# A change to a kernel

A Trainium2 kernel in raw Bass. Each change is traced through the code before it is run; then its result is given, and at the end why.

## The inputs

From the reference program:

~~~python
D_MODEL = 1024
BATCH = 1
SEQ = 256
DEPTH = 2
N_MIXERS = 2
N_SSM_LAYERS = (DEPTH + 1) // 2
N_ATTN_LAYERS = DEPTH // 2
RMS_EPS = 1e-6
SSM_GROUP = 16
SSM_GROUPS = D_MODEL // SSM_GROUP
SSM_STATE = 64
STEP_MIN = 1e-3
STEP_MAX = 1e-1
ATTN_HEAD_DIM = 64
ATTN_HEADS = D_MODEL // ATTN_HEAD_DIM
DILATED_GROUPS = ((128, 1), (512, 4), (2048, 16))
N_DIL_GROUPS = len(DILATED_GROUPS)
QKV_COLS = N_DIL_GROUPS * 3 * ATTN_HEADS * ATTN_HEAD_DIM
ATTN_BLOCK = 128
ROPE_THETA = 10000.0
PEER_HEADS = 8
PEER_N_KEYS = 128
PEER_N_EXPERTS = PEER_N_KEYS * PEER_N_KEYS
PEER_KEY_DIM = 256
PEER_HALF = PEER_KEY_DIM // 2
PEER_TOPK = 16
PEER_CHUNK = 128
kernel_name = "hybrid_s5_dilated_attn_peer"
_drawn_inputs = setup_inputs
def setup_inputs(seed: int = 0) -> dict:
    key = jax.random.key(seed)
    ks = jax.random.split(key, 20)
    f32 = jnp.float32
    nrm = jax.random.normal
    nA, nB = N_SSM_LAYERS, N_ATTN_LAYERS
    G, P, H = SSM_GROUPS, SSM_STATE, SSM_GROUP
    x = nrm(ks[0], (BATCH, SEQ, D_MODEL), f32)
    norm_mix = 1.0 + 0.02 * nrm(ks[1], (DEPTH, D_MODEL), f32)
    norm_ffn = 1.0 + 0.02 * nrm(ks[2], (DEPTH, D_MODEL), f32)
    norm_final = 1.0 + 0.02 * nrm(ks[3], (D_MODEL,), f32)
    s5_lam_re = -0.5 + 0.01 * nrm(ks[4], (nA, G, P), f32)
    s5_lam_im = jnp.pi * jnp.arange(P, dtype=f32) + 0.01 * nrm(ks[5], (nA, G, P), f32)
    s5_log_step = jax.random.uniform(ks[6], (nA, G), f32,
                                     minval=math.log(STEP_MIN), maxval=math.log(STEP_MAX))
    s5_b_re = nrm(ks[7], (nA, G, P, H), f32) * (2 * H) ** -0.5
    s5_b_im = nrm(ks[8], (nA, G, P, H), f32) * (2 * H) ** -0.5
    s5_c_re = nrm(ks[9], (nA, G, H, P), f32) * (2 * P) ** -0.5
    s5_c_im = nrm(ks[10], (nA, G, H, P), f32) * (2 * P) ** -0.5
    s5_d = nrm(ks[11], (nA, D_MODEL), f32)
    s5_w_glu = nrm(ks[12], (nA, D_MODEL, 2 * D_MODEL), f32) * D_MODEL ** -0.5
    attn_w_qkv = nrm(ks[13], (nB, D_MODEL, QKV_COLS), f32) * D_MODEL ** -0.5
    attn_w_o = nrm(ks[14], (nB, ATTN_HEADS * ATTN_HEAD_DIM, D_MODEL), f32) * (
        ATTN_HEADS * ATTN_HEAD_DIM) ** -0.5
    peer_w_q = nrm(ks[15], (DEPTH, D_MODEL, PEER_HEADS * PEER_KEY_DIM), f32) * D_MODEL ** -0.5
    peer_sub_keys = nrm(ks[16], (DEPTH, PEER_HEADS, 2, PEER_N_KEYS, PEER_HALF), f32) * PEER_HALF ** -0.5
    peer_u = nrm(ks[17], (DEPTH, PEER_N_EXPERTS, D_MODEL), f32) * D_MODEL ** -0.5
    peer_v = nrm(ks[18], (DEPTH, PEER_N_EXPERTS, D_MODEL), f32) * PEER_HEADS ** -0.5
    return {"x": x, "norm_mix": norm_mix, "norm_ffn": norm_ffn, "norm_final": norm_final,
            "s5_lam_re": s5_lam_re, "s5_lam_im": s5_lam_im, "s5_log_step": s5_log_step,
            "s5_b_re": s5_b_re, "s5_b_im": s5_b_im, "s5_c_re": s5_c_re, "s5_c_im": s5_c_im,
            "s5_d": s5_d, "s5_w_glu": s5_w_glu, "attn_w_qkv": attn_w_qkv, "attn_w_o": attn_w_o,
            "peer_w_q": peer_w_q, "peer_sub_keys": peer_sub_keys, "peer_u": peer_u,
            "peer_v": peer_v}
def setup_inputs(seed=0):
    import zlib
    import numpy as np
    out = dict(_drawn_inputs(seed))
    spreads = {}
    factors = {}
    for name, (base, spread) in spreads.items():
        noise = np.random.default_rng([zlib.crc32(name.encode()), seed]).standard_normal(out[name].shape)
        drawn = base * np.exp(spread * noise) if base else spread * noise
        out[name] = __import__('jax').numpy.asarray(drawn.astype(out[name].dtype))
    for name, factor in factors.items():
        out[name] = (out[name] * factor).astype(out[name].dtype)
    return out
~~~

## The kernel

This version passes the check below. Parts that the changes do not touch are left out, as marked.

~~~python
from collections import namedtuple
from contextlib import ExitStack
import numpy as np
import concourse.bass as bass
from concourse import mybir
F32 = mybir.dt.float32
U32 = mybir.dt.uint32
ALU = mybir.AluOpType
ACT = mybir.ActivationFunctionType
AX = mybir.AxisListType
P = 128
D = 1024
SEQ = 256
NC = SEQ // P
KT = D // P
EPS = 1e-6
GROUPS, STATE, GH = 64, 64, 16
PAIRS = GROUPS // 2
PPT = PAIRS // KT
ST = KT // 2
PPD = 2 * PPT
HALF = P // 2
HEADS, DH = 16, 64
DILATED = ((128, 1), (512, 4), (2048, 16))
NG = len(DILATED)
PH, NKEYS, TOPK = 8, 128, 16
# ... lines 27 to 31 left out
RING = 8
# ... lines 33 to 37 left out
BLOCK = 512
NH = HEADS // 2
# ... lines 40 to 42 left out
TWO_PI = 6.283185
HALF_PI = 1.5707963
ROUND = 12582912.0
# ... lines 46 to 48 left out
C_ID, C_RAMP, C_IOTA, C_COS, C_SIN, C_REP, C_ALL = 0, 128, 256, 272, 400, 528, 656
# ... lines 50 to 57 left out
def norm_event(layer, c, ffn):
    return 4 * layer + 2 * c + ffn
def build(nc, x, gains, lam, b_in, b_state, c_out, d_skip, w_glu, w_qkv, w_o, w_q, keys, experts, consts,
          masks, out):
    ctx = ExitStack()
    with ctx:
        def sb(name, shape, dt=F32):
            return ctx.enter_context(nc.sbuf_tensor(name, shape, dt))
        def sem(name):
            return ctx.enter_context(nc.semaphore(name))
        X = sb("X", [P, NC, D])
# ... lines 69 to 75 left out
        ringmem = sb("ringmem", [P, RING * 2 * D])
        area = sb("area", [P, A_WORDS])
# ... lines 78 to 86 left out
        S = sb("S", [P, 2, 2, TG])
        zs = sb("zs", [P, 5, PAIRS])
# ... lines 89 to 94 stand in the diff
        rden = sb("rden", [P, NC * HEADS])
        skip = sb("skip", [P, KT])
        ps = ctx.enter_context(nc.psum_tensor("ps", [P, 8, 512], F32))
        ident = con[:, C_ID:C_ID + P]
        ramp = con[:, C_RAMP:C_RAMP + P]
# ... lines 100 to 104 left out
        def view(t, at, *shape):
            n = int(np.prod(shape))
            v = t[:, at:at + n]
            if len(shape) == 2:
                v = v.rearrange("p (a b) -> p a b", a=shape[0])
            if len(shape) == 3:
                v = v.rearrange("p (a b c) -> p a b c", a=shape[0], b=shape[1])
            return v
        def spread(ap, axis, shape):
            return ap.unsqueeze(axis).to_broadcast(shape)
        def by_pair(t, m=0):
            return t[:, PPT * m:PPT * (m + 1), :].rearrange("p q (i a) -> p (q i) a", i=2)
        cosT = view(area, 0, ST * PPT, P)
        sinT = view(area, 2048, ST * PPT, P)
        WB = view(area, 4096, KT, 2, P)
        LB = view(area, 6144, KT, 2, P)
        CW = view(area, 8192, PAIRS, 2, 32)
        CL = view(area, 10240, PAIRS, 2, 32)
        T1, T2, T3, T4 = [view(area, 12288 + 512 * i, PPT, P) for i in range(4)]
        P1, P2, P3, P4 = [view(area, 13824 + 520 * i, PPD, HALF + 1) for i in range(4)]
        MG = [view(area, 14336 + 512 * i, PPD, HALF) for i in range(2)]
        mag, z0re, z0im, zmre, zmim = [zs[:, i, :] for i in range(5)]
        hflat = Hrep[:, :, :].rearrange("p j d -> p (j d)")
        ZR, ZI, Q1, Q2 = [view(hflat, 512 * i, PPT, P) for i in range(4)]
        SR, SI = [view(hflat, 2048 + 520 * i, PPD, HALF + 1) for i in range(2)]
        LA, LC = [view(hflat, 3088 + 256 * i, 2, P) for i in range(2)]
# ... lines 131 to 145 stand in the diff
        qs = sb("qs", [P, 512])
        def top_k_places(small, big):
# ... lines 148 to 158 left out
        places = top_k_places(qs, gflat)
# ... lines 160 to 166 stand in the diff
        K1 = view(area, 6144, NG, 4, P)
        V1 = view(area, 7680, NG, BLOCK)
        QT = view(area, 9216, NG, 4, P)
# ... lines 170 to 182 left out
        ramp_in = sem("ramp_in")
# ... lines 184 to 188 left out
        skip_in = sem("skip_in")
        zeroed = sem("zeroed")
# ... lines 191 to 206 left out
        hT_ready = sem("hT_ready")
# ... lines 208 to 216 stand in the diff
        c_ready = sem("c_ready")
        pool_step = sem("pool_step")
        zr_ready = sem("zr_ready")
        zi_ready = sem("zi_ready")
        z0_ready = sem("z0_ready")
        step_ready = sem("step_ready")
        lam_turned = sem("lam_turned")
        lamT_ready = sem("lamT_ready")
        lam_spread = sem("lam_spread")
        lb_ready = sem("lb_ready")
        bs_in = sem("bs_in")
        conv_done = sem("conv_done")
        conv_ready = sem("conv_ready")
# ... lines 230 to 232 left out
        cw_ready = sem("cw_ready")
        bu_ready = sem("bu_ready")
        bu_used = sem("bu_used")
        prod_ready = sem("prod_ready")
        y_ready = sem("y_ready")
        y_open = sem("y_open")
        y_base = sem("y_base")
# ... lines 240 to 280 left out
        class Gather:
            def __init__(self, slot):
                self.slot, self.done = slot, 0
            def at(self, phase, n):
                if phase is None:
                    return
                end = STEPS * phase + 2 * min(n, PAIRS_G)
# ... lines 288 to 293 stand in the diff
            base = [HEADS_AT + HALF_AT * half for half in range(2)]
# ... lines 295 to 323 left out
        def _(sp):
# ... lines 325 to 338 left out
            def weights(layer, c, first, last):
                for i in range(first, last):
                    n = item(layer, c, i)
                    if layer == 0:
                        src = w_glu[i] if i < WQ0 else w_q[0, i - WQ0]
                    elif i < WO:
                        src = w_qkv[i]
                    elif i < WQ1:
                        src = w_o[i - WO]
# ... lines 348 to 354 stand in the diff
                        sp.wait_ge(w_used, n - 1)
                    sp.dma_start(wt[:, n % 2].rearrange("p k n -> p (k n)"), src).then_inc(w_in[n % 2], 16)
            def next_gain(e, n):
                sp.wait_ge(normed, e + 1)
                load_gain(n)
            for i in range(4):
                sp.dma_start(wglu[i].rearrange("p k n -> p (k n)"), w_glu[i]).then_inc(glu_in[i], 16)
            sp.dma_start(con[:, C_IOTA:C_ALL], consts[:, C_IOTA:C_ALL]).then_inc(con_in, 16)
# ... lines 363 to 368 stand in the diff
            for i in range(2):
                sp.dma_start(wq_ring[i].rearrange("p k n -> p (k n)"), w_q[0, 2 + i]).then_inc(wq_in[i], 16)
            weights(0, 1, 0, 1)
            next_gain(norm_event(0, 1, 0), 2)
            sp.wait_ge(idx_ready, event(0, QUARTERS - 1))
# ... lines 374 to 389 left out
        def _(pe):
# ... lines 391 to 519 left out
            def lam_rows():
                pe.wait_ge(step_ready, 1)
                pe.transpose(ps[0:PAIRS, 0, 0:P], lr, ident)
                pe.transpose(ps[0:PAIRS, 0, P:2 * P], li, ident).then_inc(lam_turned, 1)
            def lam_to_channels(m):
                for r in range(2):
# ... lines 526 to 542 stand in the diff
                        for r in range(2):
                            for q in range(PPT):
                                quad, at = slice(32 * q, 32 * (q + 1)), r * P + i * HALF
                                last = pe.matmul(ps[:, 4 + q, at:at + HALF],
                                                 weights[quad, 2 * m + i, r, :],
# ... lines 548 to 573 stand in the diff
                states = ((0, SR), (1, SI)) if c == 0 else ((0, P1), (0, P3), (1, P2), (1, P4))
                for weights, half in ((CW, 1), (CL, 0)):
# ... lines 576 to 581 left out
                for q in range(PPT):
                    quad = slice(32 * q, 32 * (q + 1))
# ... lines 584 to 598 stand in the diff
                                         stop=(k == KT - 1), skip_group_check=True)
                        if k == KT - 1:
                            last = glu_rest(k)
                    else:
                        bank = (3, None, 0, 1)[i]
                        last = pe.matmul(ps[:, bank, :], gT[:, k, :], wglu[i][:, k, :], start=(k == 0),
                                         stop=(k == KT - 1), skip_group_check=True)
                    if k == KT - 1:
                        last.then_inc(glu_used, 1)
            def glu_rest(k):
                return pe.matmul(ps[:, 4, 0:P], gT[:, k, :], wglu[1][:, k, 384:512], start=(k == 0),
                                 stop=(k == KT - 1), skip_group_check=True)
# ... lines 611 to 639 left out
            def first_layer0():
# ... lines 641 to 644 left out
                turn_halves(H, norm_event(0, 0, 0), 0)
                pe.wait_ge(half_copied, 1)
# ... lines 647 to 677 stand in the diff
                g.at(gphase, S5_AT[0])
                pe.wait_ge(hT_ready, norm_event(0, c, 0) + 1)
# ... lines 680 to 824 left out
        def _(act):
            steps = [0]
            def link(ins):
                steps[0] += 1
                ins.then_inc(act_step, 1)
                act.wait_ge(act_step, steps[0])
# ... lines 831 to 881 left out
            def root(e):
                act.wait_ge(var_ready, e + 1)
                act.activation(stat[:, 2:3], stat[:, 1:2], ACT.Sqrt).then_inc(root_ready, 1)
# ... lines 885 to 887 left out
            def copy_half(half, event, use):
                if half == 0:
                    act.wait_ge(half_turned, use + 1)
                else:
                    act.wait_ge(turned, event + 1)
                dst, src = hT[:, 4 * half:4 * half + 4, :], ps[:, 2 + half, :]
                if use == 0:
                    last = by_parity(dst, src)
                else:
                    last = act.copy(dst.rearrange("p k t -> p (k t)"), src)
                last.then_inc((half_copied, hT_ready)[half], 1)
# ... lines 899 to 959 left out
            def last_gates():
                ph = 2 * NC - 1
                for n in range(PAIRS_G):
# ... lines 963 to 968 left out
                    if n == LAST_NORM:
                        root(8)
# ... lines 971 to 993 stand in the diff
            def gelu_y(c, k):
                u = KT * c + k
                act.wait_ge(y_ready, u + 1)
                act.activation(gT[:, k, :].rearrange("p (a b) -> p b a", b=2),
                               ps[:, 2, 0:P].rearrange("p (b a) -> p b a", b=2),
# ... lines 999 to 1005 stand in the diff
                act.copy(MS[:, :, 1:HALF], mag[:, PPD * m:PPD * (m + 1)].unsqueeze(2).to_broadcast(
                    [P, PPD, HALF - 1])).then_inc(ms_ready, 1)
            def open_states(m):
                q = slice(PPD * m, PPD * (m + 1))
# ... lines 1010 to 1037 stand in the diff
                                   ACT.Sigmoid).then_inc(sig_ready, 1)
                e = norm_event(0, 0, 1)
# ... lines 1040 to 1043 left out
                def copy_q(i, bank, parts=slice(0, QHP)):
                    act.copy(qT[:, i % 2, parts].rearrange("p k t -> p (k t)"),
                             ps[:, bank, P * parts.start:P * parts.stop]).then_inc(q_copied, 1)
# ... lines 1047 to 1149 left out
            act.activation(step, small[:, 2, :], ACT.Exp).then_inc(lam_act, 1)
            act.wait_ge(lam_dve, 1)
            act.activation(mag1, xr, ACT.Exp)
            act.activation(mag, xr, ACT.Exp, scale=2.0).then_inc(lam_act, 1)
            act.wait_ge(lam_dve, 2)
            act.activation(sn, frac1, ACT.Sin, scale=TWO_PI).then_inc(lam_act, 1)
# ... lines 1156 to 1164 stand in the diff
            root(norm_event(1, 0, 0))
            layer1(1, 0)
# ... lines 1167 to 1171 left out
            g.at(3, PAIRS_G)
            root(9)
        @block.gpsimd
        def _(pool):
            pool.memset(half_pi[:, :], HALF_PI).then_inc(zeroed, 1)
            for i in range(2):
# ... lines 1178 to 1224 stand in the diff
                if s < QUAD - 1:
# ... lines 1226 to 1239 left out
        def _(v):
            steps = [0]
            def link(ins):
                steps[0] += 1
                ins.then_inc(dve, 1)
                v.wait_ge(dve, steps[0])
# ... lines 1246 to 1296 left out
            def norm_halves(c, e, between=None):
                link(v.tensor_tensor_reduce(gflat, X[:, c, :], X[:, c, :], 1.0, 0.0, ALU.mult,
                                            ALU.add, stat[:, 0:1]))
                v.tensor_scalar(stat[:, 1:2], stat[:, 0:1], 1.0 / D, EPS, ALU.mult,
                                ALU.add).then_inc(var_ready, 1)
                if between is not None:
                    between()
                v.wait_ge(root_ready, e + 1)
                link(v.reciprocal(stat[:, 3:4], stat[:, 2:3]))
                v.wait_ge(gain_in[e % 2], 16)
                for half in range(2):
                    cols = slice(half * 512, (half + 1) * 512)
                    v.scalar_tensor_tensor(out=H[:, cols], in0=X[:, c, cols], scalar=stat[:, 3:4],
                                           in1=gains_at[e % 2][:, cols], op0=ALU.mult,
                                           op1=ALU.mult).then_inc((h_half, normed)[half], 1)
# ... lines 1312 to 1321 left out
            def s5_tables():
                v.wait_ge(ramp_in, 16)
                q, shape = slice(0, PPT), [P, PPD, HALF]
# ... lines 1325 to 1327 left out
                v.tensor_tensor(sinT[:, q, :], sinT[:, q, :], cosT[:, q, :],
                                ALU.subtract).then_inc(tab_dve, 1)
            def s5_step():
# ... lines 1331 to 1370 stand in the diff
                v.tensor_tensor(LA, lam_im, b_im, ALU.mult)
                v.tensor_tensor(l_im, lam_re, b_im, ALU.mult)
                link(v.tensor_tensor(LC, lam_im, b_re, ALU.mult))
                v.tensor_tensor(l_re, l_re, LA, ALU.subtract)
                v.tensor_tensor(l_im, l_im, LC, ALU.add).then_inc(lb_ready, 1)
                v.wait_ge(lb_ready, m + 1)
            def tile_of(t, m):
# ... lines 1378 to 1384 stand in the diff
                bre, bim = ps[:, 4:8, 0:P], ps[:, 4:8, P:2 * P]
# ... lines 1386 to 1389 left out
                v.tensor_tensor(T2, co, bim, ALU.mult).then_inc(bu_used, 1)
                v.wait_ge(bu_used, u + 1)
                link(v.tensor_tensor(T2, T2, T3, ALU.subtract))
                for src, zm in ((T1, zmre), (T2, zmim)):
                    first = by_pair(src)[:, :, 0:1]
                    last = v.tensor_tensor(first, first, zm[:, PPD * m:PPD * (m + 1)].unsqueeze(2), ALU.add)
                link(last)
            def s5_scan(c, m):
# ... lines 1398 to 1403 left out
                v.tensor_tensor_scan(flat[4], flat[0], flat[2], 0.0, ALU.mult, ALU.add).then_inc(scanned, 1)
                v.wait_ge(scanned, m + 1)
                co, si = by_pair(cosT, m), by_pair(sinT, m)
                zr, zi = by_pair(zr), by_pair(zi)
                v.wait_ge(y_ready, KT * c + 2 * m)
                p1, p2, p3, p4 = [t[:, :, 1:HALF + 1] for t in (P1, P2, P3, P4)]
                v.tensor_tensor(p1, co, zr, ALU.mult)
# ... lines 1411 to 1461 stand in the diff
                    v.wait_ge(glu_used, 2 + 2 * half)
# ... lines 1463 to 1633 left out
            def layer1(gphase, c):
# ... lines 1635 to 1655 left out
                v.tensor_tensor(X[:, c, :], X[:, c, :], banks(4, 6), ALU.add).then_inc(wo_done, 1)
# ... lines 1657 to 1661 left out
                for h in range(QH):
# ... lines 1663 to 1674 stand in the diff
            layer0(0, 1)
# ... lines 1676 to 1713 left out
    step = np.repeat(i["s5_log_step"][0], STATE).reshape(GROUPS, STATE)
# ... lines 1715 to 1758 left out
~~~

## The check

Each version is built for the chip and then run in the instruction-level simulator with its race detector on. The run must end, and the outputs must be finite and agree with the reference within bounds. A version can fail by a data race, a semaphore race, a deadlock, NaN or inf, wrong values, a read of memory that it has not written, or a refusal by the build. The simulator fills memory that was never written with NaN and refuses most reads of bytes that still belong to an earlier tile.

## Change 1, to the kernel above

~~~diff
--- before.py
+++ after.py
@@ -89,6 +89,7 @@
         conv = sb("conv", [P, KT, 32])
         stat = sb("stat", [P, 8])
         half_pi = sb("half_pi", [P, 1])
+        round_up = sb("round_up", [P, 1])
         mx = sb("mx", [P, NC * HEADS])
         nmx = sb("nmx", [P, NC * HEADS])
         den = sb("den", [P, NC * HEADS])
@@ -131,15 +132,21 @@
         lamT = view(hflat, 3600, 2, P)[0:PAIRS]
         sig = view(area, 12288, D)
         craw = view(ringmem, 0, 2, PAIRS, GH)
-        small = view(ringmem, 1024, 28, PAIRS)
-        tmpc = view(ringmem, 2048, 4, PAIRS, GH)
+        small = view(ringmem, 1024, 32, PAIRS)
+        planes = ringmem[:, 2048:3072].rearrange("p (s u r n g) -> p s u r n g", s=2, u=2, r=2, n=PPD)
+        placed = ringmem[:, 3072:4096].rearrange("p (b s w n g) -> p b s w n g", b=2, s=2, w=2, n=PPD)
+        LAMS = [X[:, 1, 2 * STATE * 4 * i:2 * STATE * 4 * (i + 1)] for i in range(2)]
         BS = wt[:, 0, 0:4, :].rearrange("p k n -> p (k n)").rearrange(
             "p (i w c) -> p i w c", i=PAIRS, w=2)
         wq_ring = [view(ringmem, 4096 * i, KT, BLOCK) for i in (2, 3)]
         wglu = [wt[:, 1]] + [view(ringmem, 4096 * i, KT, BLOCK) for i in (1, 2, 3)]
-        (lre, lim, step, xr, sn, cs, lr, li, lm1, dn, rdn, ta, tb, tc, td, cre, cim, cre2, cim2, absf,
-         mag1) = [small[:, i, :] for i in (0, 1) + tuple(range(3, 22))]
-        turns2, whole2, fracs = [small[:, i:i + 2, :] for i in (22, 24, 26)]
+        lre, lim, step, xr, sn, cs, lr, li, lm1, dn, rdn = [
+            small[:, i, :] for i in (0, 1, 3, 4, 5, 6, 7, 8, 9, 10, 11)]
+        lam_ri, li_lm1, by_re, by_im = [small[:, i:i + 2, :] for i in (0, 8, 12, 14)]
+        coefs = [small[:, 16 + 2 * i:18 + 2 * i, :] for i in range(2)]
+        by_lr, by_li, squares = [small[:, i:i + 2, :] for i in (20, 22, 12)]
+        ta, absf, mag1 = [small[:, i, :] for i in (12, 24, 25)]
+        turns2, whole2, fracs = [small[:, i:i + 2, :] for i in (26, 28, 30)]
         frac1, frac = fracs[:, 0, :], fracs[:, 1, :]
         gflat = gT[:, :, :].rearrange("p k t -> p (k t)")
         qT = view(area, 14336, 2, QHP, P)
@@ -160,7 +167,6 @@
         late_places = top_k_places(late[:, 2048:2560], late)
         def top_k_at(ph, i):
             return late_places if ph == 0 and i >= 2 else places
-        scratch = [view(gflat, 512 * i, PAIRS, GH) for i in range(2)]
         MS = view(qs, 0, PPD, HALF)
         K0 = view(area, 0, NG, 8, P)
         V0 = view(area, 3072, NG, D)
@@ -208,9 +214,11 @@
         lam_dve = sem("lam_dve")
         lam_act = sem("lam_act")
         tab_dve = sem("tab_dve")
-        x_ready = sem("x_ready")
         whole_ready = sem("whole_ready")
-        tab_pool = sem("tab_pool")
+        turns_ready = sem("turns_ready")
+        cl_zeroed = sem("cl_zeroed")
+        lam_copied = sem("lam_copied")
+        conv_open = sem("conv_open")
         mg_ready = sem("mg_ready")
         tab_act = sem("tab_act")
         coef_ready = sem("coef_ready")
@@ -288,6 +296,8 @@
                 while self.done < end:
                     self.slot(self.done)
                     self.done += 1
+        def produced(c, k):
+            return (ST + 1) * c + k // 2 + 1 + (c == 0 and k == KT - 1)
         def score_at(c, h):
             return (768 if c else 512) * (h % 2)
         def beside_heads(phase, pair):
@@ -348,7 +358,7 @@
                     else:
                         src = w_q[1, i - WQ1]
                     if n == 0:
-                        sp.wait_ge(conv_done, 1)
+                        sp.wait_ge(conv_done, ST)
                     if n == 1:
                         sp.wait_ge(glu_used, 2)
                     if n >= 2:
@@ -363,6 +373,7 @@
             load_gain(1)
             load_keys(0)
             weights(0, 0, 4, 5)
+            sp.wait_ge(lb_ready, ST)
             sp.dma_start(X[:, 1, :], x[P:2 * P, :]).then_inc(x_in[1], 16)
             weights(0, 0, 5, 6)
             sp.wait_ge(glu_used, 4)
@@ -526,17 +537,18 @@
                     for i in range(2):
                         for q in range(PPT):
                             at = PPD * m + 2 * q + i
-                            last = pe.matmul(ps[32 * q:32 * (q + 1), m % 2, (2 * r + i) * P:(2 * r + i + 1) * P],
+                            last = pe.matmul(ps[32 * q:32 * (q + 1), m == 1, (2 * r + i) * P:(2 * r + i + 1) * P],
                                              ident[0:PAIRS, at:at + 1].to_broadcast([PAIRS, 32]),
                                              lamT[:, r, :], start=True, stop=True, skip_group_check=True)
                 last.then_inc(lam_spread, 1)
-            def s5_bu(c, m):
+            def s5_bu(c, m, parts=(1, 0)):
                 u = ST * c + m
                 if m >= 1:
                     pe.wait_ge(bu_used, u)
                 if m == ST // 2:
                     pe.wait_ge(hT_ready, norm_event(0, c, 0) + 1)
-                for weights, half in ((WB, 1), (LB, 0)):
+                for half in parts:
+                    weights = (LB, WB)[half]
                     if c == 0 and half == 0:
                         pe.wait_ge(lb_ready, m + 1)
                     for i in range(2):
@@ -548,26 +560,29 @@
                                                  hT[quad, 2 * m + i, half * HALF:(half + 1) * HALF],
                                                  start=(half == 1 and i == 0 and r == 0), stop=(half == 0),
                                                  skip_group_check=True)
-                last.then_inc(bu_ready, 1)
-            def conv_blocks():
-                pe.wait_ge(bs_in, 16)
-                pe.wait_ge(cw_ready, 4)
-                for k in range(KT):
+                if 0 in parts:
+                    last.then_inc(bu_ready, 1)
+            def conv_blocks(m):
+                if m == 0:
+                    pe.wait_ge(bs_in, 16)
+                pe.wait_ge(conv_open, m + 1)
+                pe.wait_ge(cw_ready, 4 * m + 2)
+                for i in range(2):
                     for w in range(2):
                         for q in range(PPT):
-                            n = PPD * (k // 2) + 2 * q + k % 2
-                            last = pe.matmul(ps[32 * q:32 * (q + 1), 3, 32 * k:32 * (k + 1)], BS[:, n, w, :],
-                                             CW[:, n, w, :], start=(k == 0 and w == 0), stop=(w == 1),
+                            n = PPD * m + 2 * q + i
+                            last = pe.matmul(ps[32 * q:32 * (q + 1), 2, 32 * i:32 * (i + 1)], BS[:, n, w, :],
+                                             CW[:, n, w, :], start=False, stop=(w == 1),
                                              skip_group_check=True)
                 last.then_inc(conv_done, 1)
             def open_y():
                 pe.transpose(ps[:, 2, 0:P], ident, ident).then_inc(y_open, 1)
             def s5_y(c, k):
                 u, (m, i) = KT * c + k, divmod(k, 2)
-                pe.wait_ge(prod_ready, ST * c + m + 1)
-                if k == 0 and c == 0:
-                    pe.wait_ge(cw_ready, 8)
-                    pe.wait_ge(conv_ready, 1)
+                pe.wait_ge(prod_ready, produced(c, k))
+                if i == 0 and c == 0:
+                    pe.wait_ge(cw_ready, 4 * (m + 1))
+                    pe.wait_ge(conv_ready, m + 1)
                 if i == 0 and c == 1:
                     pe.wait_ge(s_open, m + 1)
                 pe.wait_ge(y_base, u + 1)
@@ -584,15 +599,18 @@
                     last = pe.matmul(ps[quad, 2, 0:HALF], conv[quad, k, :], hT[quad, k, 0:HALF],
                                      start=False, stop=True, skip_group_check=True)
                 last.then_inc(y_ready, 1)
-            def glu_first(k, based):
+            def glu_first(k):
                 pe.wait_ge(y_gelu, k + 1)
                 for i in (2, 0, 3, 1):
                     if k == 0:
                         pe.wait_ge(glu_in[i], 16)
-                        pe.wait_ge(lb_ready, ST)
+                        pe.wait_ge(lam_copied, ST - 2)
+                        pe.wait_ge(lb_ready, 2)
                     if i == 1:
-                        if based <= KT:
-                            pe.wait_ge(y_base, based)
+                        if k < KT - 2:
+                            pe.wait_ge(conv_open, k // 2 + 2)
+                        elif k == KT - 2:
+                            pe.wait_ge(y_base, KT)
                         else:
                             pe.wait_ge(y_gelu, KT)
                         last = pe.matmul(ps[:, 2, P:512], gT[:, k, :], wglu[1][:, k, 0:384], start=False,
@@ -647,31 +665,30 @@
                 pe.wait_ge(wb_in, 16)
                 s5_bu(0, 0)
                 open_y()
-                pe.wait_ge(lb_ready, 2)
                 lam_to_channels(2)
+                s5_bu(0, 1, (1,))
+                pe.wait_ge(hT_ready, norm_event(0, 0, 0) + 1)
+                conv_blocks(0)
+                pe.wait_ge(lam_copied, 1)
                 lam_to_channels(3)
-                s5_bu(0, 1)
-                pe.wait_ge(hT_ready, norm_event(0, 0, 0) + 1)
-                conv_blocks()
                 s5_y(0, 0)
+                s5_bu(0, 1, (0,))
                 s5_y(0, 1)
-                s5_bu(0, 2)
-                glu_first(0, 3)
-                s5_y(0, 2)
-                glu_first(1, 4)
-                s5_y(0, 3)
-                s5_bu(0, 3)
-                for k in range(4, KT):
-                    glu_first(k - 2, k + 1)
-                    s5_y(0, k)
-                    if k == KT - 2:
-                        pe.wait_ge(bu_used, ST)
-                        for n in range(k - 1):
-                            glu_rest(n)
-                glu_first(KT - 2, KT + 1)
-                for n in range(KT - 3, KT - 1):
+                for m in range(1, ST):
+                    glu_first(2 * m - 2)
+                    glu_first(2 * m - 1)
+                    conv_blocks(m)
+                    if m + 1 < ST:
+                        s5_bu(0, m + 1)
+                    s5_y(0, 2 * m)
+                    if m + 1 < ST:
+                        s5_y(0, 2 * m + 1)
+                glu_first(KT - 2)
+                pe.wait_ge(bu_used, ST)
+                for n in range(KT - 1):
                     glu_rest(n)
-                glu_first(KT - 1, KT + 1)
+                s5_y(0, KT - 1)
+                glu_first(KT - 1)
                 first_scores()
             def layer0(gphase, c):
                 turn(H, norm_event(0, c, 0))
@@ -971,23 +988,57 @@
             def spread_mag(m):
                 if m >= 2:
                     act.wait_ge(zi_ready, m - 1)
-                act.copy(MG[m % 2][:, :, 1:HALF], mag[:, PPD * m:PPD * (m + 1)].unsqueeze(2).to_broadcast(
+                of_pairs = mag[:, PPD * m:PPD * (m + 1)]
+                if m == ST - 1:
+                    of_pairs = of_pairs.rearrange("p (q i) -> p i q", i=2)
+                    act.copy(MG[m % 2][:, :, 1:HALF].rearrange("p (i q) a -> p i q a", i=2),
+                             of_pairs.unsqueeze(3).to_broadcast([P, 2, PPT, HALF - 1])).then_inc(mg_ready, 1)
+                    return
+                act.copy(MG[m % 2][:, :, 1:HALF], of_pairs.unsqueeze(2).to_broadcast(
                     [P, PPD, HALF - 1])).then_inc(mg_ready, 1)
-            def table(m):
+            def turns(m):
+                if m == 1:
+                    act.wait_ge(lam_dve, 2)
+                for q in range(PPT):
+                    for i in range(2):
+                        n = PPD * m + 2 * q + i
+                        last = act.activation(sinT[:, PPT * m + q, HALF * i:HALF * (i + 1)], ramp[:, 0:HALF],
+                                              ACT.Copy, scale=frac[:, n:n + 1])
+                link(last)
+                q = slice(PPT * m, PPT * (m + 1))
+                act.activation(cosT[:, q, :], sinT[:, q, :], ACT.Identity,
+                               bias=round_up[:, 0:1]).then_inc(whole_ready, 1)
+            def table(m, between=None):
                 q = slice(PPT * m, PPT * (m + 1))
                 if m == 0:
                     act.wait_ge(tab_dve, 1)
                 else:
-                    act.wait_ge(tab_pool, m)
+                    act.wait_ge(turns_ready, m)
                 link(act.activation(cosT[:, q, :], sinT[:, q, :], ACT.Abs))
                 act.activation(cosT[:, q, :], cosT[:, q, :], ACT.Sin, bias=half_pi[:, 0:1], scale=-TWO_PI)
-                act.activation(sinT[:, q, :], sinT[:, q, :], ACT.Sin, scale=TWO_PI).then_inc(tab_act, 1)
-            def place_c(n):
-                act.wait_ge(c_ready, n + 1)
-                for a in range(2):
-                    half = slice(STATE * a, STATE * (a + 1))
-                    act.activation((CW, CL)[n // 2][half, :, n % 2, GH * a:GH * (a + 1)], tmpc[half, n],
-                                   ACT.Copy, scale=(1.0, -1.0)[n % 2]).then_inc(cw_ready, 1)
+                if between is not None:
+                    between()
+                act.activation(sinT[:, q, :], sinT[:, q, :], ACT.Sin,
+                               scale=-TWO_PI if m else TWO_PI).then_inc(tab_act, 1)
+            def copy_lam(m):
+                act.wait_ge(lam_spread, m + 1)
+                act.copy(LAMS[m - 2], ps[:, 0, :]).then_inc(lam_copied, 1)
+            def place_c(m):
+                act.wait_ge(c_ready, 2 * (m + 1))
+                pairs = slice(PPD * m, PPD * (m + 1))
+                for s in range(2):
+                    for a in range(2):
+                        half = slice(STATE * a, STATE * (a + 1))
+                        act.copy((CW, CL)[s][half, pairs, :, GH * a:GH * (a + 1)],
+                                 placed[half, m % 2, s].rearrange("p w n g -> p n w g")).then_inc(cw_ready, 1)
+            def open_conv(m):
+                act.activation(ps[:, 2, 0:HALF], ramp[:, 0:HALF], ACT.Copy, scale=0.0).then_inc(conv_open, 1)
+            def take_conv(m):
+                act.wait_ge(conv_done, m + 1)
+                act.copy(conv[:, 2 * m:2 * m + 2, :].rearrange("p k c -> p (k c)"),
+                         ps[:, 2, 0:HALF]).then_inc(conv_ready, 1)
+                act.wait_ge(conv_ready, m + 1)
+                base_y(0, 2 * m)
             def base_y(c, k):
                 act.activation(ps[:, 2, 0:P], hT[:, k, :], ACT.Copy,
                                scale=skip[:, k:k + 1]).then_inc(y_base, 1)
@@ -999,7 +1050,10 @@
                                ACT.Gelu_apprx_tanh).then_inc(y_gelu, 1)
                 if k + 1 < KT:
                     act.wait_ge(y_gelu, u + 1)
-                    base_y(c, k + 1)
+                    if c == 0 and k % 2:
+                        open_conv(k // 2 + 1)
+                    else:
+                        base_y(c, k + 1)
             def spread_step(m):
                 if m:
                     act.wait_ge(scanned, m)
@@ -1010,28 +1064,34 @@
                 act.copy(P1[:, :, 0:1], z0re[:, q].unsqueeze(2))
                 act.copy(P2[:, :, 0:1], z0im[:, q].unsqueeze(2)).then_inc(s_open, 1)
             def first_layer0():
-                table(0)
-                copy_half(0, 0, 0)
+                table(0, lambda: copy_half(0, 0, 0))
                 copy_half(1, 0, 0)
+                turns(1)
                 spread_mag(0)
+                act.wait_ge(y_open, 1)
+                open_conv(0)
+                copy_lam(2)
+                turns(2)
+                act.wait_ge(zeroed, 7)
+                act.wait_ge(cl_zeroed, 1)
+                place_c(0)
+                act.wait_ge(skip_in, 16)
+                take_conv(0)
                 table(1)
+                copy_lam(3)
+                spread_mag(1)
+                turns(3)
+                gelu_y(0, 0)
+                gelu_y(0, 1)
                 table(2)
-                act.wait_ge(zeroed, 7)
-                place_c(0)
-                place_c(1)
-                act.wait_ge(skip_in, 16)
-                act.wait_ge(y_open, 1)
-                base_y(0, 0)
-                spread_mag(1)
                 table(3)
-                act.wait_ge(conv_done, 1)
-                act.copy(conv[:, :, :].rearrange("p k c -> p (k c)"), ps[:, 3, 0:32 * KT]).then_inc(conv_ready, 1)
-                place_c(2)
-                place_c(3)
-                for k in range(KT):
-                    gelu_y(0, k)
-                    if k in (1, 3):
-                        spread_mag(2 + k // 2)
+                for m in range(1, ST):
+                    place_c(m)
+                    take_conv(m)
+                    if m + 1 < ST:
+                        spread_mag(m + 1)
+                    gelu_y(0, 2 * m)
+                    gelu_y(0, 2 * m + 1)
                 for half in range(2):
                     act.wait_ge(glu_used, 2 * half + 1)
                     act.activation(sig[:, half * BLOCK:(half + 1) * BLOCK], ps[:, half, :],
@@ -1156,9 +1216,9 @@
             act.wait_ge(zeroed, 6)
             link(act.activation(absf, frac1, ACT.Abs))
             act.activation(cs, absf, ACT.Sin, bias=half_pi[:, 0:1], scale=-TWO_PI).then_inc(lam_act, 1)
+            root(0)
             act.wait_ge(lam_turned, 1)
             act.copy(lamT.rearrange("p r n -> p (r n)"), ps[0:PAIRS, 0, 0:2 * P]).then_inc(lamT_ready, 1)
-            root(0)
             first_layer0()
             layer0(0, 1)
             phase_end(0)
@@ -1178,47 +1238,42 @@
                 pool.memset(MG[i][:, :, 0:1], 0.0).then_inc(zeroed, 1)
             for z in (SR, SI):
                 pool.memset(z[:, :, 0:1], 0.0).then_inc(zeroed, 1)
+            pool.memset(round_up[:, :], ROUND).then_inc(zeroed, 1)
             pool.memset(CW.rearrange("p a b c -> p (a b c)"), 0.0).then_inc(zeroed, 1)
             steps = [0]
             def link(ins):
                 steps[0] += 1
                 ins.then_inc(pool_step, 1)
                 pool.wait_ge(pool_step, steps[0])
-            def turns(m):
-                q = slice(PPD * m, PPD * (m + 1))
-                shape = [P, PPD, HALF]
-                pool.tensor_tensor(by_pair(sinT, m), spread(ramp[:, 0:HALF], 1, shape), spread(frac[:, q], 2, shape),
-                                   ALU.mult).then_inc(x_ready, 1)
-            def part_of_turn(m):
-                q = slice(PPT * m, PPT * (m + 1))
-                pool.wait_ge(whole_ready, m)
-                pool.tensor_tensor(sinT[:, q, :], sinT[:, q, :], cosT[:, q, :],
-                                   ALU.subtract).then_inc(tab_pool, 1)
-            def c_plane(n):
-                pool.wait_ge(coef_ready, n // 2 + 1)
-                shape = [P, PAIRS, GH]
-                re, im = [spread(t, 2, shape) for t in ((cre, cim), (cre2, cim2))[n // 2]]
-                first, second, op = ((re, im, ALU.subtract), (im, re, ALU.add))[n % 2]
-                pool.tensor_tensor(tmpc[:, n], craw[:, 0], first, ALU.mult)
-                link(pool.tensor_tensor(scratch[n % 2], craw[:, 1], second, ALU.mult))
-                pool.tensor_tensor(tmpc[:, n], tmpc[:, n], scratch[n % 2], op).then_inc(c_ready, 1)
+            def c_planes(m):
+                pairs = slice(PPD * m, PPD * (m + 1))
+                shape = [P, 2, PPD, GH]
+                for s in range(2):
+                    for u in range(2):
+                        last = pool.tensor_tensor(
+                            planes[:, s, u], craw[:, :, pairs, :],
+                            coefs[s][:, u, pairs].unsqueeze(1).unsqueeze(3).to_broadcast(shape), ALU.mult)
+                link(last)
+                if m >= 2:
+                    pool.wait_ge(cw_ready, 4 * (m - 1))
+                for s in range(2):
+                    out = placed[:, m % 2, s]
+                    pool.tensor_tensor(out[:, 0], planes[:, s, 0, 0], planes[:, s, 1, 1], ALU.add)
+                    pool.tensor_tensor(out[:, 1], planes[:, s, 1, 0], planes[:, s, 0, 1],
+                                       ALU.subtract).then_inc(c_ready, 1)
+                pool.wait_ge(c_ready, 2 * (m + 1))
             def last_state(m):
                 q, end = slice(PPD * m, PPD * (m + 1)), slice(HALF, HALF + 1)
                 pool.tensor_copy(z0re[:, q].unsqueeze(2), SR[:, :, end])
                 pool.tensor_copy(z0im[:, q].unsqueeze(2), SI[:, :, end]).then_inc(z0_ready, 1)
-            pool.wait_ge(ramp_in, 16)
-            pool.wait_ge(lam_dve, 2)
-            for m in range(1, ST):
-                turns(m)
-            pool.memset(CL.rearrange("p a b c -> p (a b c)"), 0.0).then_inc(zeroed, 1)
-            for m in range(1, ST):
-                part_of_turn(m)
             pool.wait_ge(craw_in, 16)
-            for n in range(4):
-                c_plane(n)
+            pool.wait_ge(coef_ready, 2)
+            c_planes(0)
             for m in range(ST):
-                pool.wait_ge(prod_ready, m + 1)
+                pool.wait_ge(prod_ready, produced(0, 2 * m + 1))
                 last_state(m)
+                if m + 1 < ST:
+                    c_planes(m + 1)
             for s in range(2 * NC * STEPS):
                 phase, at = divmod(s, STEPS)
                 n, j = divmod(at, QUAD)
@@ -1331,40 +1386,38 @@
                 v.wait_ge(lam_act, 4)
                 v.tensor_tensor(lr, mag1, cs, ALU.mult)
                 v.tensor_tensor(li, mag1, sn, ALU.mult).then_inc(step_ready, 1)
-            def whole_turns(m):
+            def part_of_turn(m):
                 q = slice(PPT * m, PPT * (m + 1))
-                v.wait_ge(x_ready, m)
-                v.tensor_scalar(cosT[:, q, :], sinT[:, q, :], ROUND, -ROUND, ALU.add,
-                                ALU.add).then_inc(whole_ready, 1)
+                v.wait_ge(whole_ready, m)
+                v.scalar_tensor_tensor(out=sinT[:, q, :], in0=cosT[:, q, :], scalar=ROUND, in1=sinT[:, q, :],
+                                       op0=ALU.subtract, op1=ALU.subtract).then_inc(turns_ready, 1)
             def s5_norms():
-                v.tensor_tensor(ta, lre, lre, ALU.mult)
-                link(v.tensor_tensor(tb, lim, lim, ALU.mult))
-                link(v.tensor_tensor(dn, ta, tb, ALU.add))
+                v.wait_ge(step_ready, 1)
+                link(v.tensor_tensor(squares, lam_ri, lam_ri, ALU.mult))
+                v.tensor_scalar(lm1, lr, -1.0, None, ALU.add)
+                link(v.tensor_tensor(dn, squares[:, 0, :], squares[:, 1, :], ALU.add))
                 v.reciprocal(rdn, dn)
             def s5_coef():
-                s5_norms()
-                v.wait_ge(step_ready, 1)
-                link(v.tensor_scalar(lm1, lr, -1.0, None, ALU.add))
-                v.tensor_tensor(ta, lm1, lre, ALU.mult)
-                v.tensor_tensor(tb, li, lim, ALU.mult)
-                v.tensor_tensor(tc, li, lre, ALU.mult)
-                link(v.tensor_tensor(td, lm1, lim, ALU.mult))
-                v.tensor_tensor(cre, ta, tb, ALU.add)
-                link(v.tensor_tensor(cim, tc, td, ALU.subtract))
-                v.tensor_tensor(cre, cre, rdn, ALU.mult)
-                v.tensor_tensor(cim, cim, rdn, ALU.mult).then_inc(coef_ready, 1)
+                two = [P, 2, PAIRS]
+                (cre, ncim), (cre2, ncim2) = [[t[:, i, :] for i in range(2)] for t in coefs]
+                v.tensor_tensor(by_re, li_lm1, spread(lre, 1, two), ALU.mult)
+                link(v.tensor_tensor(by_im, li_lm1, spread(lim, 1, two), ALU.mult))
+                v.tensor_tensor(cre, by_re[:, 1, :], by_im[:, 0, :], ALU.add)
+                link(v.tensor_tensor(ncim, by_im[:, 1, :], by_re[:, 0, :], ALU.subtract))
+                v.tensor_tensor(coefs[0], coefs[0], spread(rdn, 1, two), ALU.mult).then_inc(coef_ready, 1)
                 v.wait_ge(coef_ready, 1)
-                v.tensor_tensor(ta, cre, lr, ALU.mult)
-                v.tensor_tensor(tb, cim, li, ALU.mult)
-                v.tensor_tensor(tc, cre, li, ALU.mult)
-                link(v.tensor_tensor(td, cim, lr, ALU.mult))
-                v.tensor_tensor(cre2, ta, tb, ALU.subtract)
-                v.tensor_tensor(cim2, tc, td, ALU.add).then_inc(coef_ready, 1)
+                v.tensor_tensor(by_lr, coefs[0], spread(lr, 1, two), ALU.mult)
+                link(v.tensor_tensor(by_li, coefs[0], spread(li, 1, two), ALU.mult))
+                v.tensor_tensor(cre2, by_lr[:, 0, :], by_li[:, 1, :], ALU.add)
+                v.tensor_tensor(ncim2, by_lr[:, 1, :], by_li[:, 0, :], ALU.subtract).then_inc(coef_ready, 1)
             def s5_lb(m):
                 v.wait_ge(lam_spread, m + 1)
                 if m == 0:
                     v.wait_ge(wb_in, 16)
-                lam_re, lam_im = [ps[:, m % 2, 2 * P * r:2 * P * (r + 1)].rearrange("p (i n) -> p i n", i=2)
+                if m >= 2:
+                    v.wait_ge(lam_copied, m - 1)
+                src = ps[:, m, :] if m < 2 else LAMS[m - 2]
+                lam_re, lam_im = [src[:, 2 * P * r:2 * P * (r + 1)].rearrange("p (i n) -> p i n", i=2)
                                   for r in range(2)]
                 (b_re, b_im), (l_re, l_im) = [[t[:, 2 * m:2 * m + 2, r, :] for r in range(2)] for t in (WB, LB)]
                 v.tensor_tensor(l_re, lam_re, b_re, ALU.mult)
@@ -1378,7 +1431,7 @@
                 return t[:, PPT * m:PPT * (m + 1), :]
             def s5_rotate(c, m):
                 u = ST * c + m
-                v.wait_ge(prod_ready, u)
+                v.wait_ge(prod_ready, produced(c, 2 * m - 1))
                 v.wait_ge(bu_ready, u + 1)
                 v.wait_ge(tab_act, m + 1)
                 co, si = tile_of(cosT, m), tile_of(sinT, m)
@@ -1411,51 +1464,75 @@
                 v.tensor_tensor(p2, si, zr, ALU.mult)
                 v.scalar_tensor_tensor(out=p3, in0=si, scalar=-1.0, in1=zi, op0=ALU.mult, op1=ALU.mult)
                 v.tensor_tensor(p4, co, zi, ALU.mult).then_inc(prod_ready, 1)
-            def first_rotate(m):
+            def part_tile(t, i):
+                if i is None:
+                    return t
+                return t.rearrange("p q t -> p (q t)")[:, 2 * P * i:2 * P * (i + 1)].rearrange(
+                    "p (q a) -> p q a", q=PPT)
+            def part_cols(i):
+                return slice(0, P) if i is None else slice(HALF * i, HALF * (i + 1))
+            def first_rotate(m, i=None):
+                u, cols = m + (i or 0), part_cols(i)
+                t1, t2, t3, t4 = [part_tile(t, i) for t in (T1, T2, T3, T4)]
                 v.wait_ge(bu_ready, m + 1)
                 v.wait_ge(tab_act, m + 1)
-                co, si = tile_of(cosT, m), tile_of(sinT, m)
-                bre, bim = ps[:, 4:8, 0:P], ps[:, 4:8, P:2 * P]
-                v.tensor_tensor(T1, co, bre, ALU.mult)
-                if m:
-                    v.wait_ge(prod_ready, m)
-                v.tensor_tensor(T2, si, bim, ALU.mult)
-                v.tensor_tensor(T3, si, bre, ALU.mult)
-                v.tensor_tensor(T4, co, bim, ALU.mult).then_inc(bu_used, 1)
-                v.wait_ge(bu_used, m + 1)
-                v.tensor_tensor(T1, T1, T2, ALU.add)
-                link(v.tensor_tensor(T4, T4, T3, ALU.subtract))
-            def first_scan(m):
+                co, si = tile_of(cosT, m)[:, :, cols], tile_of(sinT, m)[:, :, cols]
+                bre, bim = [ps[:, 4:8, r * P + cols.start:r * P + cols.stop] for r in range(2)]
+                v.tensor_tensor(t1, co, bre, ALU.mult)
+                if u:
+                    v.wait_ge(prod_ready, u)
+                v.tensor_tensor(t2, si, bim, ALU.mult)
+                v.tensor_tensor(t3, si, bre, ALU.mult)
+                last = v.tensor_tensor(t4, co, bim, ALU.mult)
+                if i == 0:
+                    link(last)
+                else:
+                    last.then_inc(bu_used, 1)
+                    v.wait_ge(bu_used, m + 1)
+                v.tensor_tensor(t1, t1, t2, ALU.add)
+                link(v.tensor_tensor(t4, t4, t3, ALU.subtract))
+            def first_scan(m, i=None):
+                u, cols = m + (i or 0), part_cols(i)
+                t1, t2, t3, t4, zr, zi, q1, q2 = [part_tile(t, i) for t in (T1, T2, T3, T4, ZR, ZI, Q1, Q2)]
+                mg = MG[m % 2] if i is None else MG[m % 2][:, PPT * i:PPT * (i + 1), :]
                 v.wait_ge(mg_ready, m + 1)
-                for src, dst, ready in ((T1, ZR, zr_ready), (T4, ZI, zi_ready)):
-                    v.tensor_tensor_scan(dst.rearrange("p q t -> p (q t)"),
-                                         MG[m % 2].rearrange("p q t -> p (q t)"),
+                for src, dst, ready in ((t1, zr, zr_ready), (t4, zi, zi_ready)):
+                    v.tensor_tensor_scan(dst.rearrange("p q t -> p (q t)"), mg.rearrange("p q t -> p (q t)"),
                                          src.rearrange("p q t -> p (q t)"), 0.0,
                                          ALU.mult, ALU.add).then_inc(ready, 1)
-                co, si = tile_of(cosT, m), tile_of(sinT, m)
-                v.wait_ge(zr_ready, m + 1)
-                v.tensor_tensor(Q1, co, ZR, ALU.mult)
-                v.tensor_tensor(Q2, si, ZR, ALU.mult)
-                v.wait_ge(zi_ready, m + 1)
-                v.tensor_tensor(T2, si, ZI, ALU.mult)
-                link(v.tensor_tensor(T3, co, ZI, ALU.mult))
+                co, si = tile_of(cosT, m)[:, :, cols], tile_of(sinT, m)[:, :, cols]
+                v.wait_ge(zr_ready, u + 1)
+                v.tensor_tensor(q1, co, zr, ALU.mult)
+                v.tensor_tensor(q2, si, zr, ALU.mult)
+                v.wait_ge(zi_ready, u + 1)
+                v.tensor_tensor(t2, si, zi, ALU.mult)
+                link(v.tensor_tensor(t3, co, zi, ALU.mult))
                 if m:
                     v.wait_ge(y_ready, 2 * m)
                     v.wait_ge(z0_ready, m)
-                v.tensor_tensor(SR[:, :, 1:HALF + 1], by_pair(Q1), by_pair(T2), ALU.subtract)
-                v.tensor_tensor(SI[:, :, 1:HALF + 1], by_pair(Q2), by_pair(T3), ALU.add).then_inc(prod_ready, 1)
+                for out, a, b, op in ((SR, q1, t2, ALU.subtract), (SI, q2, t3, ALU.add)):
+                    if i is None:
+                        last = v.tensor_tensor(out[:, :, 1:HALF + 1], by_pair(a), by_pair(b), op)
+                    else:
+                        last = v.tensor_tensor(out.rearrange("p (q i) t -> p q i t", i=2)[:, :, i, 1:HALF + 1],
+                                               a, b, op)
+                last.then_inc(prod_ready, 1)
             def first_layer0():
+                s5_lb(0)
                 s5_coef()
-                whole_turns(3)
-                s5_lb(0)
+                first_rotate(0)
+                part_of_turn(1)
+                first_scan(0)
                 s5_lb(1)
-                first_rotate(0)
-                for m in range(ST):
-                    if m + 2 < ST:
-                        s5_lb(m + 2)
+                part_of_turn(2)
+                part_of_turn(3)
+                for m in range(1, ST - 1):
+                    first_rotate(m)
+                    s5_lb(m + 1)
                     first_scan(m)
-                    if m + 1 < ST:
-                        first_rotate(m + 1)
+                for i in range(2):
+                    first_rotate(ST - 1, i)
+                    first_scan(ST - 1, i)
                 for half in range(2):
                     cols = slice(half * BLOCK, (half + 1) * BLOCK)
                     v.wait_ge(sig_ready, half + 1)
@@ -1663,12 +1740,12 @@
                     for part in range(TOPK_PARTS):
                         g.at(gphase, HEAD_PARTS[h][part])
                         top_k_part(LAST[h][0], 0, part, LAST[h][2])
+            v.memset(CL.rearrange("p a b c -> p (a b c)"), 0.0).then_inc(cl_zeroed, 1)
             s5_lambda()
             s5_tables()
             s5_step()
-            whole_turns(1)
             v.wait_ge(x_in[0], 16)
-            norm_halves(0, 0, lambda: whole_turns(2))
+            norm_halves(0, 0, s5_norms)
             first_layer0()
             norm_scale(1, norm_event(0, 1, 0), normed, h_spread, 2 * QUAD)
             top_k(None, 0, *FIRST[1])
~~~

### Trace

1. Hunks in order.
- `round_up` is a new [P,1] buffer.
- `small` grows to 32 rows (ringmem 1024..2048), with rows renamed. `planes` takes 2048..3072, `placed` 3072..4096. `LAMS` are two 512-word halves of `X[:, 1]`. `scratch` goes.
- Semaphores: `x_ready` and `tab_pool` go; `turns_ready`, `cl_zeroed`, `lam_copied`, `conv_open` come. `produced` counts five products in chunk 0.
- SP: item 0 waits `conv_done` ST; the `X[:, 1]` load waits `lb_ready` ST.
- PE: lambda rows 2 and 3 use bank 0; `s5_bu` can run in parts; conv runs per m in bank 2; `glu_first` and `first_layer0` are reordered.
- ACT: `turns`, `copy_lam`, `place_c(m)`, `open_conv`, `take_conv`; `root(0)` is earlier.
- Pool: `c_planes(m)`; `zeroed` is renumbered.
- DVE: `part_of_turn`, `s5_norms`/`s5_coef`, `s5_lb` from `LAMS`, a split last tile, a CL memset.

2. Are the row names and sizes right? PAIRS=32, KT=8, PPT=4, ST=4, PPD=8. The list gives lr=7, li=8, lm1=9, dn=10, rdn=11, so `li_lm1` is rows 8..9 = (li, lm1). The highest row is 31, and 32·32=1024 words. `planes` is 2·2·2·8·16=1024, as is `placed`; both end at 4096, where `wglu[1]` begins.

3. Coefficient algebra. `by_re`=(li·lre, lm1·lre) and `by_im`=(li·lim, lm1·lim). Then cre=lm1·lre+li·lim and ncim=lm1·lim−li·lre=−cim. Next cre2=cre·lr+ncim·li and ncim2=ncim·lr−cre·li=−cim2. In `c_planes`, w=0 is c_re·cre+c_im·ncim, the real part; w=1 is c_re·ncim−c_im·cre, minus the imaginary part. The old code had scale −1.0 there, so the signs agree.
`rdn` and `lm1` are written in `s5_norms`, run as `between`. Later links on DVE, such as the one on `stat[:, 3:4]`, cover them before `s5_coef`.

4. Turns. ACT writes x=ramp·frac into sinT with n=8m+2q+i, matching `by_pair`, links, then cosT=x+ROUND through `round_up`. `round_up` is the sixth `zeroed` increment, and ACT has passed `act.wait_ge(zeroed, 6)`. DVE computes (cosT−ROUND)−sinT = −fraction. `scale=-TWO_PI if m else TWO_PI` restores the sign, and cos uses Abs. The values agree. CW is now increment seven; `place_c(0)` follows `zeroed` 7 and `cl_zeroed` 1.

5. Lambda in bank 0. The removed `pe.wait_ge(lb_ready, 2)` protected banks 0 and 1. For m=2 only bank 0 is overwritten, its reader being `s5_lb(0)`; the preceding `s5_bu(0, 0)` waits `lb_ready` 1. For m=3, `pe.wait_ge(lam_copied, 1)` stands in front. `s5_lb(1)` reads bank 1, which GLU first writes after `lb_ready` 2, and bank 0 after `lam_copied` 2. The index `m == 1` is a Python bool equal to 0 or 1; it acts as an integer index, though that is the least ordinary operand here.
`LAMS`: ACT writes, DVE waits `lam_copied` m−1, and SP loads `X[:, 1]` only after `lb_ready` 4. That orders both.

6. Conv in bank 2: do the bits hold? `open_y` transposes fp32 into columns 0..127. The Trainium skill's PSUM page says that a TensorE write sets bits per quadrant and column, a first-matmul flag clears the rest of the bank, and ACT writes change none. `open_conv` therefore leaves zeros with bits set, and `start=False` adds onto them. `take_conv` copies 64 columns, waits, then `base_y` seeds; `s5_y` accumulates. Columns 128..511 still have clear bits, so GLU at k=0 overwrites and later ones add.

7. Can PE and ACT meet in bank 2? `glu_first(0)` and `(1)` wait `conv_open` 2, issued after `gelu_y(0,1)`. ACT's next touch is `take_conv(1)` after `conv_done` 2, which PE posts after both. k=2,3 wait 3; k=4,5 wait 4. k=6 waits `y_base` 8: `base_y` runs for each k once, and ACT then waits `y_ready` 8, which `s5_y(0,7)` posts after `glu_first(6)`. k=7 waits `y_gelu` 8. No overlap on any trip.

8. Deadlock, first trip. ACT: table(0), halves, turns(1), `y_open`; PE reaches `open_y` after `lb_ready` 1, for which DVE's `s5_lb(0)` needs `lam_spread` 1 and the `wb_in` load. `root(0)` before `lam_turned` needs `var_ready` 1, and `step_ready` already follows `lam_act` 4. `copy_lam(2)` needs `lam_spread` 3, the next PE item. `place_c(0)` needs `coef_ready` 2, ahead of `first_rotate(0)`. `conv_blocks(0)` sits behind `bu_used` 1, which needs `tab_act` 1, already posted. `table(1)` needs `turns_ready` 1 from DVE after `first_rotate(0)`.
Then `copy_lam(3)`, turns(3), `gelu_y(0,0)` on product 1. `s5_bu(0,1,(0,))` gets `lb_ready` 2 from `s5_lb(1)`; its earlier half left started accumulations in banks 4..7 that nothing between touches.

9. Middle and last trips. m=1: `first_rotate(1)` has `bu_ready` 2 and `tab_act` 2; `place_c(1)` has `c_ready` 4 after `last_state(0)`; `s5_bu(0,2)` has `bu_used` 2 and `lb_ready` 3. `c_planes(2)` reuses `placed` slot 0 after `cw_ready` 4. At m=3, `conv_blocks(3)` waits `cw_ready` 14, posted in `place_c(3)`. SP sits at `conv_done` 4, then `lb_ready` 4; the following `weights(0, 0, 5, 6)` already awaited GLU, so nothing printed behind it feeds chunk 0. The layer closes without a cycle.

10. The split tile. For m=3 the temporaries are laid out (i q a); `spread_mag(3)` permutes `mag` alike, with column 0 still zero. `zr_ready` is awaited at 4 and 5, products at 4 and 5. `bu_used` is incremented only for i=1, so it totals 4. Does i=1's write to SR meet `s5_y(0,6)`? It writes only pairs 2q+1, and `s5_y(0,6)` has i=0; the exact slice is left out. `last_state(3)` waits `produced(0,7)`=3+1+1=5. For c=1, `produced(1,-1)`=5, then 6, 7, 8, matching single increments. `glu_rest` enters bank 4 after `bu_used` 4.

11. Weighing: no fault was found. The riskiest new access is conv accumulating in bank 2 beside GLU and y; `pe.wait_ge(conv_open, k // 2 + 2)` closes it. Residual doubt lies in unprinted waits on `prod_ready`, the bool index, and the interleaved SR halves. The forecast is a pass.

Verdict before the run: it passes the check (chance of passing: 83 in 100).

### Result

The version passed the check. It also gave the right result on a Trainium2 chip.

## Why change 1 passed

A near version failed with a data race:

~~~text
RaceCondition: Single-core race (core 0)
READ(area) without proper synchronization with prior op WRITE(area) which is Pool instruction #7, but this READ is only synchronized with Pool instructions through #6.
Prior Instruction I-7795 :  PL Memset out=[dt.float32@area_set+14336:[[15904, 128], [64, 8]]] mode=Const constant=0  update:S[zeroed]++1
[cut]
~~~

From that version to this one:

~~~diff
--- before.py
+++ after.py
@@ -1214,5 +1214,5 @@
             act.wait_ge(lam_dve, 2)
             act.activation(sn, frac1, ACT.Sin, scale=TWO_PI).then_inc(lam_act, 1)
-            act.wait_ge(zeroed, 2)
+            act.wait_ge(zeroed, 6)
             link(act.activation(absf, frac1, ACT.Abs))
             act.activation(cs, absf, ACT.Sin, bias=half_pi[:, 0:1], scale=-TWO_PI).then_inc(lam_act, 1)
@@ -1235,9 +1235,9 @@
         def _(pool):
             pool.memset(half_pi[:, :], HALF_PI).then_inc(zeroed, 1)
-            pool.memset(round_up[:, :], ROUND).then_inc(zeroed, 1)
             for i in range(2):
                 pool.memset(MG[i][:, :, 0:1], 0.0).then_inc(zeroed, 1)
             for z in (SR, SI):
                 pool.memset(z[:, :, 0:1], 0.0).then_inc(zeroed, 1)
+            pool.memset(round_up[:, :], ROUND).then_inc(zeroed, 1)
             pool.memset(CW.rearrange("p a b c -> p (a b c)"), 0.0).then_inc(zeroed, 1)
             steps = [0]
~~~

The easiest place to break was column 0 of `MG`, which Pool zeroes and the first scan multiplies by. ACT fills only `[:, :, 1:HALF]`, then raises `mg_ready`; before its scans `first_scan` waits only for `mg_ready`. Its order behind Pool's memset therefore passes through ACT's `act.wait_ge(zeroed, 6)`. The change removes `x_ready`, by which DVE formerly heard from Pool directly.

Here the increments run `half_pi`, `MG` twice, `SR`, `SI`, `round_up`, then `CW`, so six cover both `MG` buffers and `round_up`. The near version put `round_up` second and waited for 2, which covers only `half_pi` and `round_up`. The message's write at `area_set+14336`, `[64, 8]`, is the memset of `MG[0]` column 0, Pool instruction #7; the read is ordered only through #6, the `round_up` memset by position. The reader is not named: likely the DVE scan of tile 0. ACT's later `act.wait_ge(zeroed, 7)` comes after `spread_mag(0)`, too late for that signal.

The deciding rule, from the code and message, is that a signal passed on by another engine carries, of a third engine's work, only what that engine had already awaited, directly or through others. The GPSIMD skill page agrees that a Pool instruction's completion gates only what waits on its semaphore.

The trace in hindsight. Step 4 came nearest: it counted `round_up` as the sixth `zeroed` increment and tied it to the wait for 6, but only for `round_up`. Step 10 says "with column 0 still zero" without asking what orders Pool's memset before the DVE scan, so the real risk stayed unexamined.

Step 2 is false in "both end at 4096": `planes` ends at 3072, only `placed` at 4096. Step 9 is false in "nothing printed behind it feeds chunk 0": `weights(0, 0, 5, 6)` stands behind and loads for layer 0, chunk 0. Its account of SP also rests on left-out lines for `item`, and step 10's SR slice on left-out lines, as it says.

The pass settles the doubts over `prod_ready`, the bool index and the SR halves.

To carry over. When a change inserts or reorders increments of a counted semaphore, or removes a direct signal between two engines, recount which writes each wait covers, including those a third engine relies on only through a relayed signal such as `mg_ready`.
